# A change to a kernel

A Trainium2 kernel in Tile for eight cores. Each change is traced through the code before it is run; then its result is given, and at the end why.

## The inputs

From the reference program:

~~~python
D_MODEL = 1024
BATCH = 1
SEQ = 256
DEPTH = 2
GRID_W = 64
CTX_LEN = 256
HEAD_DIM = 64
D_MIX = D_MODEL
CONV_CH = D_MIX // 4
NA_HEADS = (3 * D_MIX // 8) // HEAD_DIM
NA_DIM = NA_HEADS * HEAD_DIM
SW_HEADS = (D_MIX - CONV_CH - NA_DIM) // HEAD_DIM
SW_KV_HEADS = 2
SW_DIM = SW_HEADS * HEAD_DIM
SW_KV_DIM = SW_KV_HEADS * HEAD_DIM
CONV_WIDTH = 3
NA_WIN_R = 8
NA_WIN_C = 16
NA_QB = 16
NA_KB = NA_QB + NA_WIN_C
SW_RADIUS = 128
SW_BLOCK = 128
ROPE_THETA = 10000.0
D_FF = 2816
N_EXPERTS = 8
TOP_K = 2
D_FF_EXPERT = 3584
N_DENSE = (DEPTH + 1) // 2
N_MOE = DEPTH // 2
EPS = 1e-6
NEG_INF = -1e30
Q_SPLITS = [CONV_CH, 2 * CONV_CH, 3 * CONV_CH, 3 * CONV_CH + NA_DIM]
KV_OFF = 3 * CONV_CH + NA_DIM + SW_DIM
KV_SPLITS = [NA_DIM, 2 * NA_DIM, 2 * NA_DIM + SW_KV_DIM]
KV_WIDTH = 2 * NA_DIM + 2 * SW_KV_DIM
D_IN = KV_OFF + KV_WIDTH
kernel_name = "hybrid_ctxprefix_conv_natten_swa_moe"
_drawn_inputs = setup_float32
def setup_float32(seed: int = 0) -> dict:
    key = jax.random.key(0)
    ks = iter(jax.random.split(key, 24))
    def nrm(shape, scale):
        return jax.random.normal(next(ks), shape, jnp.float32) * scale
    return {
        'x': nrm((BATCH, SEQ, D_MODEL), 1.0),
        'c': nrm((BATCH, D_MODEL), 1.0),
        'ctx': nrm((BATCH, CTX_LEN, D_MODEL), 1.0),
        'c_ctx': nrm((D_MODEL,), 1.0),
        'w_ada': nrm((DEPTH, D_MODEL, 6 * D_MODEL), 0.5 * D_MODEL ** -0.5),
        'b_ada': nrm((DEPTH, 6 * D_MODEL), 0.02),
        'g_norm1': 1.0 + nrm((DEPTH, D_MODEL), 0.02),
        'g_norm2': 1.0 + nrm((DEPTH, D_MODEL), 0.02),
        'w_in': nrm((DEPTH, D_MODEL, D_IN), D_MODEL ** -0.5),
        'conv_w': nrm((DEPTH, CONV_WIDTH, CONV_CH), CONV_WIDTH ** -0.5),
        'na_rpb': nrm((DEPTH, NA_HEADS, 2 * NA_WIN_R - 1, 2 * NA_WIN_C - 1), 0.1),
        'sw_sink': nrm((DEPTH, SW_HEADS), 0.5),
        'g_mix': 1.0 + nrm((DEPTH, D_MIX), 0.02),
        'w_out': nrm((DEPTH, D_MIX, D_MODEL), D_MIX ** -0.5),
        'ffn_w_gate': nrm((N_DENSE, D_MODEL, D_FF), D_MODEL ** -0.5),
        'ffn_w_up': nrm((N_DENSE, D_MODEL, D_FF), D_MODEL ** -0.5),
        'ffn_w_down': nrm((N_DENSE, D_FF, D_MODEL), D_FF ** -0.5),
        'w_router': nrm((N_MOE, D_MODEL, N_EXPERTS), D_MODEL ** -0.5),
        'moe_w_gate': nrm((N_MOE, N_EXPERTS, D_MODEL, D_FF_EXPERT), D_MODEL ** -0.5),
        'moe_w_up': nrm((N_MOE, N_EXPERTS, D_MODEL, D_FF_EXPERT), D_MODEL ** -0.5),
        'moe_w_down': nrm((N_MOE, N_EXPERTS, D_FF_EXPERT, D_MODEL), D_FF_EXPERT ** -0.5),
        'g_final': 1.0 + nrm((D_MODEL,), 0.02),
    }
def setup_float32(seed=0):
    import zlib
    import numpy as np
    out = dict(_drawn_inputs(seed))
    spreads = {}
    factors = {'g_norm1': 3.727,
     'g_norm2': 3.225,
     'na_rpb': 8.0,
     'sw_sink': 8.0,
     'g_mix': 4.162,
     'g_final': 2.737}
    for name, (base, spread) in spreads.items():
        noise = np.random.default_rng([zlib.crc32(name.encode()), seed]).standard_normal(out[name].shape)
        drawn = base * np.exp(spread * noise) if base else spread * noise
        out[name] = __import__('jax').numpy.asarray(drawn.astype(out[name].dtype))
    for name, factor in factors.items():
        out[name] = (out[name] * factor).astype(out[name].dtype)
    return out
def setup_inputs():
    return {k: jnp.asarray(v).astype(jnp.bfloat16) for k, v in setup_float32(0).items()}
~~~

## The kernel

This version passes the check below. Parts that the changes do not touch are left out, as marked.

~~~python
import numpy as np
import ml_dtypes
import concourse.bass as bass
from concourse import mybir
from contextlib import ExitStack
BF = mybir.dt.bfloat16
F16 = mybir.dt.float16
F32 = mybir.dt.float32
I16 = mybir.dt.int16
I32 = mybir.dt.int32
U32 = mybir.dt.uint32
ALU = mybir.AluOpType
# ... lines 13 to 18 left out
def input_shard_spec():
    return {
# ... lines 21 to 29 left out
        "moe_w_down": (None, None, ALL8, None),
# ... lines 31 to 46 left out
    row = (t // 64).astype(np.float32)[:, None] * inv
# ... lines 48 to 71 left out
    row = np.concatenate([np.arange(512).astype(np.float16).view(np.int16),
                          np.arange(1, 257).astype(ml_dtypes.bfloat16).view(np.int16),
                          np.ones(128, ml_dtypes.bfloat16).view(np.int16),
                          np.tile(np.arange(8), 2).astype(np.float32).view(np.int16)])
    return np.tile(row, (128, 1))
def kernel(tc, ins, outs):
    nc = tc.nc
    V, S, G, T, Q = nc.vector, nc.scalar, nc.gpsimd, nc.tensor, nc.sync
# ... lines 80 to 84 left out
    with ExitStack() as es:
        cp = es.enter_context(tc.sbuf_pool(name="const", bufs=1))
        wk = es.enter_context(tc.sbuf_pool(name="work", bufs=2))
        NW = 11
# ... lines 89 to 93 left out
        def mm():
            return ps("mm", 4)
# ... lines 96 to 99 left out
        def big(shape, dt, name):
            return wk.tile(shape, dt, name=name, tag="ring", bufs=NW)
# ... lines 102 to 111 left out
        def bulk(dst, src, cost=None):
            dma = Q.dma_start(out=dst, in_=src)
            size = cost or int(np.prod(dst.shape)) * 2
            ahead = size
            for other, osize in reversed(chunks):
                ahead += osize
                if ahead > IN_FLIGHT:
                    tc.add_manual_dep(dma.ins, other.ins.name, mybir.DependencyInfo(mybir.DependencyClass.Sync, mybir.DependencyReason.DATA), reason="a short DMA queue in front of the exchanges")
                    break
            chunks.append((dma, size))
            return dma
# ... lines 123 to 125 left out
        Q.dma_start(out=ccb[:, 0:1], in_=ins["c"].rearrange("o p -> p o"))
        S.dma_start(out=ccb[:, 1:2], in_=ins["c_ctx"][:].unsqueeze(1))
        S.preload_act_table_set("natural_log_exp_and_others")
        wada[0, 0] = big([128, 2048], BF, "wada00")
        Q.dma_start(out=wada[0, 0][:], in_=ins["w_ada"][0, :, 0:2048])
        xt[0] = big([128, 2, 1024], BF, "xt0")
        Q.dma_start(out=xt[0][:], in_=ins["x"][0].rearrange("(t p) f -> p t f", p=128))
# ... lines 133 to 136 left out
        S.dma_start(out=rows1[:], in_=ins["b_ada"].rearrange("l (b c) -> (l b) c", c=128))
        rows2 = cp.tile([40, 128], BF, name="rows2")
        S.dma_start(out=rows2[0:16, :], in_=ins["g_norm1"].rearrange("l (b c) -> (l b) c", c=128))
        S.dma_start(out=rows2[16:32, :], in_=ins["g_norm2"].rearrange("l (b c) -> (l b) c", c=128))
        S.dma_start(out=rows2[32:40, :], in_=ins["g_final"].rearrange("(b c) -> b c", c=128))
# ... lines 142 to 144 left out
        V.memset(epst[:], EPS)
        onef = cp.tile([128, 1], F32, name="onef")
        V.memset(onef[:], 1.0)
        onesb = cp.tile([128, 1], BF, name="onesb")
        V.memset(onesb[:], 1.0)
        ones15 = cp.tile([128, 1], BF, name="ones15")
        V.memset(ones15[:], 1.5)
# ... lines 152 to 158 stand in the diff
            V.memset(t_[:, 256:512], 0.0)
        ucv = [cp.tile([32, 258], F16, name=f"ucv{st}") for st in range(2)]
        for st in range(2):
            V.memset(ucv[st][:], 0.0)
        wbank = ps("w", 1)
        def dummy(n):
            for _ in range(n):
                T.matmul(wbank[:], lhsT=zb[:, 0:128], rhs=zb[:], start=True, stop=True)
# ... lines 167 to 176 left out
        cact = cp.tile([128, 2], F16, name="cact")
        V.tensor_tensor(out=cact[:], in0=cex[:], in1=ccb[:], op=ALU.mult)
# ... lines 179 to 181 left out
        def load_rpb(l, eng, after=None):
            for u, (h, blk) in enumerate(((hA, s), (hA, s1), (hB, s))):
# ... lines 184 to 186 left out
                flat = ins["na_rpb"][l].rearrange("h r c -> (h r c)")
                v = flat[bass.ds(off, 1)]
                for j in range(2):
                    ap = bass.AP(tensor=v.tensor, offset=v.offset + 31 * j - 48, ap=[[1, 64], [31, 4], [1, 64]])
                    dma = eng.dma_start(out=f[64 * j:64 * j + 64], in_=ap)
                    if after is not None:
                        tc.add_manual_dep(dma.ins, after.ins.name, mybir.DependencyInfo(mybir.DependencyClass.Sync, mybir.DependencyReason.DATA), reason="the first exchange goes before it on the Pool queue")
# ... lines 194 to 196 left out
        def load_win(l):
            w = win[l] = big([128, 8, 480], BF, f"win{l}")
            src = ins["w_in"][l].rearrange("(k p) c -> p k c", p=128)
            def ld(lo, n, off, mx):
                off = off.with_bounds(min_val=0, max_val=mx)
                if l:
                    bulk(w[:, :, lo:lo + n], src[:, :, bass.ds(off, n)], 4 * 128 * 8 * n)
                else:
                    Q.dma_start(out=w[:, :, lo:lo + n], in_=src[:, :, bass.ds(off, n)])
            ld(WK, 64, 1536 + b * 192 + s * 128 + a * (768 - b * 128 - s * 128), 2368)
            ld(WK + 64, 64, 1600 + b * 192 + a * (704 - b * 128), 2368)
            yield
            ld(WQ, 64, 768 + p * 192 + s * 128, 1472)
            ld(WQ + 64, 64, 832 + p * 192, 1472)
            yield
# ... lines 212 to 215 left out
            yield
# ... lines 217 to 222 left out
        next(w0)
        Q.dma_start(out=xt[1][:], in_=ins["ctx"][0].rearrange("(t p) f -> p t f", p=128))
        next(w0)
        Q.dma_start(out=tab, in_=d_tab[bass.ds(a, 1)].rearrange("o p c -> p (o c)"))
        Q.dma_start(out=mask2[:], in_=d_mask[bass.ds((a * 2 + s).with_bounds(min_val=0, max_val=3), 1)].rearrange("o p (u t) -> p (o u) t", u=2))
        next(w0)
        n_coll = [0]
        def gather(dst, src, rearrange=False):
            n_coll[0] += 1
            with tc.high_priority(), tc.collective(replica_groups=RG, shared_outs=[dst], sems=1, stream=f"s{n_coll[0]}") as cc:
                (r,) = cc.sems
                if rearrange:
                    inc = cc.remote_dma_broadcast_einops(dst, src, remote_sem=r, rearrange="R p S f -> S p R f")
                else:
                    inc = cc.remote_dma_broadcast_einops(dst, src, remote_sem=r, repeat="R p f -> S p R f")
                cc.wait_inc(r, inc, acquire=[dst])
        ada = [cp.tile([128, 48, 2], F32, name=f"ada{l}") for l in range(2)]
        badaT = cp.tile([128, 96], F32, name="badaT")
        colsT = cp.tile([128, 40], F32, name="colsT")
        def ada_mm(pt, lo, i0, i1, wsrc):
            for i in range(i0, i1):
                w_, o_ = wsrc(lo + i)
                T.matmul(pt[:, 2 * i:2 * i + 2], lhsT=w_[:, o_:o_ + 128], rhs=cact[:], start=True, stop=True)
# ... lines 246 to 252 stand in the diff
            n = hi - lo
            red = wk.tile([128, n, 2], F32, name="adared", tag="adared", bufs=1)
            V.tensor_reduce(red[:].rearrange("p n t -> p (n t)"), dst[:].rearrange("p r c -> p c r"), axis=AX.X, op=ALU.add)
            V.tensor_tensor(out=ada[l][:, lo:hi, :], in0=red[:],
                            in1=badaT[:, 48 * l + lo:48 * l + hi].unsqueeze(2).to_broadcast([128, n, 2]), op=ALU.add)
        hold = {}
        dummy(2)
        apt = mm()
        ada_mm(apt, 0, 0, 16, lambda i: (wada[0, 0], i * 128))
        d00 = ada_gather(apt, 16)
        load_rpb(0, G, hold["adasrc"])
# ... lines 264 to 268 left out
        for l in range(2):
            G.dma_start(out=cwb[:, l, :], in_=ins["conv_w"][l, :, bass.ds(pid * 32, 32)].rearrange("w c -> c w"))
        for i, h in ((0, hA), (1, hB)):
            G.dma_start(out=sinkb[:, i, :], in_=ins["sw_sink"][:, bass.ds((h - a * 6).with_bounds(min_val=0, max_val=5), 1)].rearrange("l o -> o l").partition_broadcast(128))
        for i, h in ((0, hA), (1, hB)):
            G.dma_start(out=gmb[64 * i:64 * i + 64, :], in_=ins["g_mix"][:, bass.ds((256 + h * 64).with_bounds(min_val=256, max_val=960), 64)].rearrange("l c -> c l"))
        G.dma_start(out=gmc[:], in_=ins["g_mix"][:, bass.ds(pid * 32, 32)].rearrange("l c -> c l"))
        G.dma_start(out=wrt[:], in_=ins["w_router"][0].rearrange("(k p) e -> p k e", p=128))
# ... lines 277 to 281 left out
        G.tensor_scalar(nsink[:], in0=sinkb[:], scalar1=fsk, scalar2=osk, op0=ALU.mult, op1=ALU.add)
        G.tensor_scalar_mul(nsink[:], nsink[:], -1.0)
        dcw = cp.tile([32, 2, 3, 32], BF, name="dcw")
        for l in range(2):
            for w in range(3):
                G.tensor_scalar(dcw[:, l, w, :], in0=identb[0:32, 0:32], scalar1=cwf[:, l, w:w + 1], scalar2=None, op0=ALU.mult)
        G.tensor_copy(gm[:], gmb[:])
        G.tensor_copy(gmcf[:], gmc[:])
        ident = cp.tile([128, 128], F16, name="ident")
# ... lines 291 to 304 left out
        def sumsq_v(st):
            V.tensor_tensor_reduce(out=junk2, in0=xt[st][:, 0, :], in1=xt[st][:, 0, :], scale=1.0, scalar=0.0, op0=ALU.mult, op1=ALU.add, accum_out=ssx[:, st, 0:1])
        def sumsq_s(st):
            S.activation(junk, xt[st][:, 1, :], ACT.Square, accum_out=ssx[:, st, 1:2])
        def first_diag(st):
            r, _ = rstd(ssx[:, st, :], 2, 1.0 / 1024, f"f{st}")
            d = wk.tile([128, 2, 2, 128], F16, name="fdg", tag="fdg", bufs=1)
            for t in range(2):
                V.tensor_scalar_mul(d[:, t, 0, :], ident[:], r[:, t:t + 1])
            for t in range(2):
                V.scalar_tensor_tensor(d[:, t, 1, :], in0=ident[:], scalar=r[:, t:t + 1], in1=d[:, t, 0, :], op0=ALU.mult, op1=ALU.subtract)
            return d
        def transposes(st, d):
            xTp[st] = [mm() for _ in range(4)]
# ... lines 319 to 322 left out
        def modulate_first(st, on_act=(1, 3, 5, 7)):
            yi = wk.tile([128, 8, 260], I16, name="yfirst", tag=f"yall{st}", bufs=1)
            y = yi[:].bitcast(F16)
            for k in range(8):
                src = xTp[st][k // 2][:, (k % 2) * 256:(k % 2) * 256 + 256]
                if k in on_act:
                    S.activation(y[:, k, 0:256], src, ACT.Identity, scale=aall[:, k, st:st + 1], bias=ada[0][:, k, st:st + 1])
                else:
                    V.tensor_scalar(y[:, k, 0:256], in0=src, scalar1=aall[:, k, st:st + 1], scalar2=ada[0][:, k, st:st + 1], op0=ALU.mult, op1=ALU.add)
# ... lines 332 to 364 left out
        def set_shift(l, j):
            t = shc[l, j] = cp.tile([128, 8, 2], F16, name=f"shc{l}{j}")
            V.tensor_copy(t[:], ada[l][:, 8 * j:8 * j + 8, :])
        def shift_cols(l, j, parts, name):
# ... lines 369 to 373 left out
            for i0, i1 in ((i, j_) for i, j_ in spans([M for _, _, M in parts])):
# ... lines 375 to 377 left out
        def spans(sizes):
            i = 0
            while i < len(sizes):
# ... lines 381 to 383 left out
                yield i, j
# ... lines 385 to 388 left out
        def make_bias(l):
            for u, half in ((0, 0), (1, 1), (2, 0)):
                pt = pst()
                T.matmul(pt[:, 0:256], lhsT=rev, rhs=rpf[l, u][:].rearrange("p r c -> p (r c)"), start=True, stop=True)
                V.scalar_tensor_tensor(bias[l, u][:, 0:256], in0=pt[:, 0:256], scalar=f8, in1=mask2[:, half, :], op0=ALU.mult, op1=ALU.add)
        kT = {}
        vv = {}
        def kv_tiles(l):
            kT[l] = wk.tile([128, 512], F16, name=f"kT{l}", tag="kT", bufs=1)
            vv[l] = wk.tile([128, 4, 128], F16, name=f"vv{l}", tag="vv", bufs=1)
        def proj(l, st, c0, M):
            pt = mm()
# ... lines 401 to 403 left out
        def proj_v(l, st):
            pv = mm()
# ... lines 406 to 409 left out
        def put_v(l, st, pv):
            if l == 0:
                S.copy(vv[l][:, 2 * st:2 * st + 2, :], pv[:, 0:256].rearrange("p (t c) -> p t c", t=2))
            else:
                for t in range(2):
                    V.scalar_tensor_tensor(vv[l][:, 2 * st + t, :], in0=pv[:, t * 128:(t + 1) * 128], scalar=rcol[st][:, t:t + 1], in1=bc["v"][:, st, :], op0=ALU.mult, op1=ALU.add)
        def rope_in(l, pt):
            q16 = wk.tile([128, 256], F16, name="q16", tag="q16", bufs=2)
            if l == 0:
                S.copy(q16[:], pt[:, 0:256])
            else:
                V.tensor_tensor(out=q16[:], in0=pt[:, 0:256], in1=Rb[0][:], op=ALU.mult)
# ... lines 422 to 426 left out
        def rope_sum(q16, pr, outs_, cols=None):
            t1 = wk.tile([128, 256], F32, name="rt1", tag="rt1", bufs=1)
            t2 = wk.tile([128, 256], F32, name="rt2", tag="rt2", bufs=1)
            if cols is None:
                V.tensor_tensor(out=t1[:], in0=q16[:], in1=cos, op=ALU.mult)
                V.tensor_tensor(out=t2[:], in0=pr[:, 0:256], in1=sin, op=ALU.mult)
            else:
                V.scalar_tensor_tensor(t1[:], in0=q16[:], scalar=cols[0], in1=cos, op0=ALU.add, op1=ALU.mult)
                V.scalar_tensor_tensor(t2[:], in0=pr[:, 0:256], scalar=cols[1], in1=sin, op0=ALU.add, op1=ALU.mult)
            for dst, sl in outs_:
                V.tensor_tensor(out=dst, in0=t1[:, sl], in1=t2[:, sl], op=ALU.add)
        def q_tile(st):
            return wk.tile([128, 256], F16, name="qo", tag=f"qo{st}", bufs=1)
        def q_outs(qo):
            return [(qo[:, i * 128:(i + 1) * 128], bass.ds((blk * 128).with_bounds(min_val=0, max_val=128), 128)) for i, blk in ((0, s), (1, s1))]
        def conv_in(l, st, pc):
            e = wk.tile([32, 2, 256], F32, name="cvx", tag=f"snd{st}", bufs=1)
            S.copy(e[:, 0, :], pc[64:96, 0:256])
# ... lines 445 to 451 stand in the diff
                    G.tensor_scalar(t_, in0=t_, scalar1=bc["c"][:, i, st:st + 1], scalar2=None, op0=ALU.add)
                G.tensor_tensor(out=u[:, 1:257], in0=h[:], in1=e[:, 0, :], op=ALU.mult)
            else:
                V.tensor_tensor(out=u[:, 1:257], in0=pc[0:32, 0:256], in1=e[:, 0, :], op=ALU.mult)
            return pc, u, e
# ... lines 457 to 463 stand in the diff
            for hh in range(2):
                V.tensor_scalar_mul(pay[64 + 32 * hh:96 + 32 * hh, 128:256], y[:, 128 * hh:128 * hh + 128], gmcf[:, l:l + 1])
            sq = wk.tile([32, 256], BF, name="cvsq", tag="cvsq", bufs=1)
            S.activation(sq[:], y[:], ACT.Square)
            for t in range(2):
                T.matmul(po[:, 258 + t:259 + t], lhsT=sq[:, t * 128:(t + 1) * 128], rhs=ones15[0:32, :], start=True, stop=True)
        spt = [la_tile(516, F32) for u in range(3)]
# ... lines 471 to 473 left out
        def mixer(l, st, qo, conv, fill):
# ... lines 475 to 479 left out
            pay = payi[:].bitcast(F16)
            po = pss()
            rows = [slice(64, 128) if u == 2 else slice(0, 64) for u in range(3)]
            qc = [slice(128, 256) if u == 1 else slice(0, 128) for u in range(3)]
            pS, P, rs, PT, d = {}, {}, {}, {}, {}
            def scores(u):
                pS[u] = mm()
                T.matmul(pS[u][:, 0:W], lhsT=qo[rows[u], qc[u]], rhs=kT[l][rows[u], k0:k0 + W], start=True, stop=True)
            def soft(u):
# ... lines 489 to 495 stand in the diff
                ri = wk.tile([128, 1], F32, name="ri", tag="ri", bufs=4)
                V.reciprocal(ri[:], rs[u][:])
                d[u] = wk.tile([128, 128], F16, name="dg", tag="dg", bufs=3)
                V.tensor_scalar_mul(d[u][:], ident[:], ri[:])
            def turn(u):
                pT = pst()
                for kt in range(nk):
                    T.matmul(pT[:, kt * 128:(kt + 1) * 128], lhsT=P[u][:, kt * 128:(kt + 1) * 128], rhs=d[u][:], start=True, stop=True)
                PT[u] = wk.tile([128, 512], F16, name="PT", tag="PT", bufs=2)
                S.copy(PT[u][:, 0:W], pT[:, 0:W])
            def values(u):
                for kt in range(nk):
                    T.matmul(po[rows[u], qc[u]], lhsT=vv[l][:, (kt if st == 0 else 2 + kt), rows[u]], rhs=PT[u][:, kt * 128:(kt + 1) * 128], start=kt == 0, stop=kt == nk - 1)
# ... lines 509 to 512 left out
            fill()
# ... lines 514 to 517 left out
            fill()
# ... lines 519 to 526 left out
            S.activation(sq[0:64, :], po[0:64, 0:256], ACT.Square)
            V.tensor_scalar_mul(pay[0:64, 0:256], po[0:64, 0:256], g_[0:64])
            fill()
            values(2)
            conv_out(l, y, pay, po)
            S.activation(sq[64:128, 0:128], po[64:128, 0:128], ACT.Square)
            V.tensor_scalar_mul(pay[64:128, 0:128], po[64:128, 0:128], g_[64:128])
            T.matmul(po[:, 257:258], lhsT=sq[0:64, 128:256], rhs=onesb[0:64, :], start=True, stop=True)
            T.matmul(po[:, 256:257], lhsT=sq[:, 0:128], rhs=onesb[:], start=True, stop=True)
            p32 = payi[:, 256:264].bitcast(F32)
            V.tensor_copy(p32[:, 2:4], po[:, 258:260])
            V.tensor_copy(p32[:, bass.ds(s1, 1)], po[:, 257:258])
            V.tensor_copy(p32[:, bass.ds(s, 1)], po[:, 256:257])
# ... lines 540 to 542 left out
        def load_wout(l):
            w = wout[l]
            src = ins["w_out"][l]
            hv = src[256:1024, :].rearrange("(g h c) f -> c g h f", h=3, c=64)
            for ss in range(2):
                bulk(w[0:64, ss::2, :], hv[:, :, 2 * ss, :], 4 * 64 * 4 * 128)
                bulk(w[64:128, ss::2, :], hv[:, :, 1, :], 4 * 64 * 4 * 128)
        def load_wcv(l):
            for hh in range(2):
                bulk(wcv[64 + 32 * hh:96 + 32 * hh, :, hh, :], ins["w_out"][l, 0:256, :].rearrange("(r c) f -> c r f", c=32), 4 * 32 * 8 * 128)
# ... lines 553 to 559 left out
        def a_own(l, j, gi, name):
            t = cp.tile([128, 2], F32, name=name)
            V.tensor_scalar(t[:], in0=adao[l][:, j, :], scalar1=1.0, scalar2=gcol[:, gi:gi + 1], op0=ALU.add, op1=ALU.mult)
            return t
        def outproj(l, st, mx):
            w = wout[l]
            sv = mx[:, :, 256:264].bitcast(F32)
            ms = wk.tile([128, 3, 2], F32, name="ms", tag="ms", bufs=2)
            V.tensor_reduce(ms[:, 0, :], sv[:, :, 2:4].rearrange("p r c -> p c r"), axis=AX.X, op=ALU.add)
            V.tensor_reduce(ms[:, 1:3, :], sv[:, :, 0:2].rearrange("p (g q) c -> p g c q", g=2), axis=AX.X, op=ALU.add)
            r, _ = rstd(ms[:].rearrange("p g c -> p (g c)"), 6, 1.0 / 384, "o")
            hl = split(r[:], 6, "o")
            m16 = mx[:].bitcast(F16)
            yield
            res = []
            pc = mm()
# ... lines 576 to 595 stand in the diff
                    S.copy(R[:, 512:768], p2[:, 0:256])
            yield
# ... lines 598 to 604 stand in the diff
            yield
        def send_norm(st, acol):
            yi = wk.tile([128, 260], I16, name="ysrc", tag=f"ysrc{st}", bufs=1)
            y = yi[:].bitcast(F16)
            sq = wk.tile([128, 256], BF, name="xsq", tag="xsq", bufs=2)
            S.activation(sq[:], xres[st][:], ACT.Square)
            V.tensor_scalar_mul(y[:, 0:256], xres[st][:], acol)
            pt = pst()
            for t in range(2):
                T.matmul(pt[:, t:t + 1], lhsT=sq[:, t * 128:(t + 1) * 128], rhs=onesb[:], start=True, stop=True)
            V.tensor_copy(yi[:, 256:260].bitcast(F32), pt[:, 0:2])
            yai = wk.tile([128, 8, 260], I16, name="yall", tag=f"yall{st}", bufs=1)
            gather(yai[:], yi[:])
            yy[st] = yai[:].bitcast(F16)
            return yai
        fw = {}
        def load_ffn():
# ... lines 622 to 624 left out
            for nm, key in (("g", "ffn_w_gate"), ("u", "ffn_w_up")):
                for h in range(4):
                    bulk(fw[nm][:, 2 * h:2 * h + 2, :], ins[key][0].rearrange("(k p) f -> p k f", p=128)[:, 2 * h:2 * h + 2, :])
            for m in range(2):
                bulk(fw["d"][:, m, :], ins["ffn_w_down"][0, 128 * m:128 * m + 128, :])
            bulk(fw["d"][0:96, 2, :], ins["ffn_w_down"][0, 256:352, :])
        class Ffn:
            def __init__(self, st, hl):
                self.st, self.hl = st, hl
                self.act = wk.tile([128, 3, 256], F16, name="fact", tag=f"fact{st}", bufs=1)
            def gate_up(self, m):
                st = self.st
                M = 128 if m < 2 else 96
                ig, iu = (m, 2 + m) if m < 2 else (4, 5)
                pg, pu = mm(), mm()
                for pt, w in ((pg, fw["g"]), (pu, fw["u"])):
                    for k in range(8):
                        T.matmul(pt[0:M, 0:256], lhsT=w[:, k, m * 128:m * 128 + M], rhs=yy[st][:, k, 0:256], start=k == 0, stop=k == 7)
                if m == 0:
                    norm_rows(st, self.hl)
                R = Rb[st]
                g_ = wk.tile([128, 256], F32, name="fgn", tag="fgn", bufs=2)
                V.tensor_tensor(out=g_[0:M, :], in0=pg[0:M, 0:256], in1=R[0:M, :], op=ALU.mult)
                e_ = wk.tile([128, 256], F32, name="fex", tag="fex", bufs=2)
# ... lines 649 to 658 stand in the diff
                for f2 in range(4):
                    pd = mm()
                    for ff in range(2):
                        f = 2 * f2 + ff
                        for m in range(3):
                            M = 128 if m < 2 else 96
                            T.matmul(pd[:, ff * 256:ff * 256 + 256], lhsT=fw["d"][0:M, m, f * 128:(f + 1) * 128], rhs=self.act[0:M, m, :], start=m == 0, stop=m == 2)
                    dst = snd[:, 2 * f2:2 * f2 + 2, :].rearrange("p k t -> p (k t)")
                    if f2 % 2:
                        V.tensor_copy(dst, pd[:])
                    else:
                        S.copy(dst, pd[:])
                rcv = wk.tile([128, 8, 256], F16, name="rcv", tag=f"rcv{st}", bufs=1)
                gather(rcv[:], snd[:], rearrange=True)
                self.rcv = rcv
            def reduce(self):
                st = self.st
                pa = mm()
                for r in range(8):
                    T.matmul(pa[:, 0:256], lhsT=ident[:], rhs=self.rcv[:, r, :], start=r == 0, stop=r == 7)
                V.scalar_tensor_tensor(xres[st][:], in0=pa[:, 0:256], scalar=adao[0][:, 5, st:st + 1], in1=xres[st][:], op0=ALU.mult, op1=ALU.add)
        moec = cp.tile([128, 928], I16, name="moec")
        iota0 = moec[:, 0:512].bitcast(F16)
        iota1 = moec[:, 512:768].bitcast(BF)
        onesq = moec[:, 768:896].bitcast(BF)
        iota8 = moec[:, 896:928].bitcast(F32).rearrange("p (t e) -> p t e", t=2)
        ew = {}
        def load_piece(q):
            e, j = divmod(q, 3)
            if j < 2:
                gu = big([128, 4, 896], BF, f"gu{j}")
                for c0, nm in ((0, "moe_w_gate"), (448, "moe_w_up")):
                    src = ins[nm][0, e].rearrange("(k p) f -> p k f", p=128)
                    for h in range(2):
                        bulk(gu[:, 2 * h:2 * h + 2, c0:c0 + 448], src[:, 4 * j + 2 * h:4 * j + 2 * h + 2, :])
                ew[e, j] = gu
            else:
                wd = big([128, 3, 1024], BF, "wd")
                src = ins["moe_w_down"][0, e]
                bulk(wd3[e % NT][0:64, :], src[0:64, :])
                for m in range(3):
                    bulk(wd[:, m, :], src[64 + 128 * m:192 + 128 * m, :])
                ew[e, 2] = wd
        def load_pieces(q0, q1):
            for q in range(q0, min(q1, 24)):
                load_piece(q)
        def small(shape, nm, dt=F32):
            return wk.tile(shape, dt, name=nm, tag=nm, bufs=1)
        class Route:
            pass
        route = Route()
        def route_consts():
# ... lines 711 to 715 left out
            shr = cp.tile([128, 1024], F16, name="shr")
# ... lines 717 to 732 left out
        def send_tok(diag, extra, nm):
            w = 1 + extra
            pi = wk.tile([128, 256 + 4 * w], I16, name="tsrc" + nm, tag="ysrc0", bufs=1)
            y = pi[:].bitcast(F16)
            sq = wk.tile([128, 256], BF, name="xsq", tag="xsq", bufs=2)
            S.activation(sq[:], xres[0][:], ACT.Square)
            pts = [mm(), mm()]
# ... lines 740 to 753 left out
            R, _ = rstd(st[:, :, extra], 2, 1.0 / 1024, nm)
            return ya[:].bitcast(F16), st, R
        def receive_tokens():
            ya, st, R = route.ya, route.st, route.R
# ... lines 758 to 760 left out
            V.tensor_tensor(out=L[:], in0=st[:, :, 0:8], in1=R[:].unsqueeze(2).to_broadcast([128, 2, 8]), op=ALU.mult)
# ... lines 762 to 787 left out
            V.scalar_tensor_tensor(lp[:].rearrange("p t e -> p (t e)"), in0=pq[:, 16:32], scalar=1.0,
                                   in1=sl[:, :, 0:8], op0=ALU.add, op1=ALU.mult)
# ... lines 790 to 792 left out
            h2f = wk.tile([128, 2, 8, 128], F16, name="h2f", tag="mx1", bufs=1)
            h2t = wk.tile([128, 2, 8, 128], BF, name="h2t", tag="snd0", bufs=1)
            for t in range(2):
                S.activation(h2f[:, t], ya[:, :, t * 128:(t + 1) * 128], ACT.Copy, scale=R[:, t:t + 1])
                V.tensor_tensor(out=h2t[:, t], in0=h2f[:, t], in1=route.shr[:].rearrange("p (r c) -> p r c", c=128), op=ALU.add)
            route.h2t = h2t
        def gates():
# ... lines 800 to 807 left out
            V.tensor_tensor(out=g[:, 1, :], in0=g[:, 0, :], in1=ex[:], op=ALU.mult)
            route.g = g
        def combine_matrix():
# ... lines 811 to 814 left out
            for j, e_ in ((0, route.e1), (1, route.e2)):
                m_ = small([128, 2, 8], f"sjm{j}")
                V.tensor_tensor(out=m_[:], in0=ap_[:], in1=e_[:], op=ALU.mult)
                V.tensor_reduce(sj[:, j, :], m_[:], axis=AX.X, op=ALU.add)
            sg = wk.tile([128, 4, 256], F16, name="sg", tag="mx0", bufs=1)
            gt = wk.tile([128, 2, 512], F16, name="gtm", tag="mx1", bufs=1)
            gu_ = wk.tile([128, 512], F16, name="gtu", tag="R", bufs=1)
            for t in range(2):
                V.tensor_scalar(gt[:, t, :], in0=iota0, scalar1=sj[:, 0, t:t + 1], scalar2=g[:, 0, t:t + 1], op0=ALU.is_equal, op1=ALU.mult)
                V.tensor_scalar(gu_[:], in0=iota0, scalar1=sj[:, 1, t:t + 1], scalar2=g[:, 1, t:t + 1], op0=ALU.is_equal, op1=ALU.mult)
# ... lines 825 to 832 left out
        def expert_banks():
            for i in range(6):
                b_ = mm() if i < 4 else pss() if i == 4 else wbank
                T.matmul(b_[:], lhsT=zb[:, 0:128], rhs=zb[:], start=True, stop=True)
                banks.append(b_)
        def experts():
# ... lines 839 to 843 left out
            ysl = lb[:, 0:6144].bitcast(F16).rearrange("p (f c) -> p f c", f=8)
            act2 = [lb[:, 6144 + 1024 * i:7168 + 1024 * i].bitcast(BF).rearrange("p (m c) -> p m c", m=4) for i in range(2)]
            sact = [lb[:, 8192 + 1024 * i:9216 + 1024 * i].bitcast(F16).rearrange("p (m c) -> p m c", m=4) for i in range(2)]
            hgs = [wk.tile([128, 8, 256], BF, name=f"hg{i}", tag=("yall1", "snd1")[i], bufs=1) for i in range(2)]
            rcv = [wk.tile([128, 8, 256], F16, name=f"mrcv{i}", tag=f"rcv{i}", bufs=1) for i in range(2)]
            route.rcv = rcv
            regs = {}
            def prep(e):
                n = nc.values_load(route.cnt[0:1, e:e + 1], engines=[PE_, AC_], min_val=1, max_val=256, skip_runtime_bounds_check_because=why)
                base = nc.values_load(route.cnt[0:1, 8 + e:9 + e], engines=[AC_, DV_], min_val=256 if e == 7 else 0, max_val=512, skip_runtime_bounds_check_because=whyb)
                r1 = T.shape_register(e % 4)
                T.move_shape([r1], [[(1, n)]])
                a1, a2 = S.shape_register(2 * (e % 2)), S.shape_register(2 * (e % 2) + 1)
                S.move_shape([a1], [[(1, n)]])
                S.move_shape([a2], [[(1, n), (256, 2)]])
# ... lines 859 to 865 stand in the diff
                for k2 in range(4):
                    P = pst()[:].rearrange("p (a c) -> p a c", a=2)
                    for kk in range(2):
                        k = 2 * k2 + kk
                        for t in range(2):
                            T.matmul(P[:, kk, :].shape_from_register(r1), lhsT=route.h2t[:, t, k, :], rhs=oh[:, t, :].shape_from_register(r1), start=t == 0, stop=t == 1)
                    S.activation(hg[:, 2 * k2:2 * k2 + 2, :].shape_from_register(a2), P.shape_from_register(a2), ACT.Copy)
            def gate_up(e):
                r1, a1, a2, _ = regs[e]
                gu = (ew[e, 0], ew[e, 1])
                hg, act, s_ = hgs[e % 2], act2[e % 2], sact[e % 2]
                Ps = [b_[:].rearrange("p (a c) -> p a c", a=2) for b_ in banks[0:4]]
                where = [(0, 0), (0, 1), (1, 0), (1, 1), (2, 0), (2, 1), (3, 0)]
                for u, (bk, half) in enumerate(where):
                    for k in range(8):
                        T.matmul(Ps[bk][:, half, :].shape_from_register(r1), lhsT=gu[k // 4][:, k % 4, u * 128:u * 128 + 128], rhs=hg[:, k, :].shape_from_register(r1), start=k == 0, stop=k == 7)
                    if u == 1:
                        S.activation(s_[64:128, 0:2, :].shape_from_register(a2), Ps[0][0:64].shape_from_register(a2), ACT.Silu)
                        S.activation(s_[0:64, 1:3, :].shape_from_register(a2), Ps[0][64:128].shape_from_register(a2), ACT.Silu)
                    if u == 3:
                        S.activation(s_[64:128, 2:4, :].shape_from_register(a2), Ps[1][0:64].shape_from_register(a2), ACT.Silu)
                        S.activation(s_[0:64, 3, :].shape_from_register(a1), Ps[1][64:128, 0, :].shape_from_register(a1), ACT.Silu)
                        V.tensor_tensor(out=act[0:64, 3, :], in0=Ps[1][64:128, 1, :], in1=s_[64:128, 0, :], op=ALU.mult)
                    if u == 5:
                        V.tensor_tensor(out=act[:, 0:2, :], in0=Ps[2], in1=s_[:, 1:3, :], op=ALU.mult)
                    if u == 6:
                        V.tensor_tensor(out=act[:, 2, :], in0=Ps[3][:, 0, :], in1=s_[:, 3, :], op=ALU.mult)
            def down(e):
                r1, a1, a2, base = regs[e]
                wd, w3 = ew[e, 2], wd3[e % NT]
                act = act2[e % 2]
                for f2 in range(4):
                    P = banks[4 + f2 % 2][:].rearrange("p (a c) -> p a c", a=2)
                    for ff in range(2):
                        f = 2 * f2 + ff
                        for i, m in enumerate((3, 0, 1, 2)):
                            w_ = (w3[:] if m == 3 else wd[:, m, :])[:, f * 128:(f + 1) * 128]
                            T.matmul(P[:, ff, :].shape_from_register(r1), lhsT=w_, rhs=act[:, m, :].shape_from_register(r1), start=i == 0, stop=i == 3)
                    dst = ysl[:, 2 * f2:2 * f2 + 2, bass.ds(base, 256)]
                    if f2 % 2:
                        S.copy(dst, P)
                    else:
                        V.tensor_copy(dst, P)
            S.preload_act_table_set("silu_and_others")
            prep(0)
            gather_e(0)
            for e in range(8):
                if e < 7:
                    prep(e + 1)
                gate_up(e)
                if e < 7:
                    gather_e(e + 1)
                load_pieces(NW + 3 * e, NW + 3 * e + 2)
                down(e)
                load_pieces(NW + 3 * e + 2, NW + 3 * e + 3)
                if e == 0:
                    combine_matrix()
                if e >= 6:
                    gather(rcv[e - 6][:], ysl[:, :, 256 * (e - 6):256 * (e - 6) + 256], rearrange=True)
        def finish():
            ysum = wk.tile([128, 4, 128], F16, name="ysum", tag="oacc", bufs=1)
            for h in range(2):
                pt = pst()
                for jj in range(2):
                    for r in range(8):
                        T.matmul(pt[:, jj * 128:(jj + 1) * 128], lhsT=route.rcv[h][:, r, jj * 128:(jj + 1) * 128], rhs=ident[:], start=r == 0, stop=r == 7)
# ... lines 932 to 936 left out
            V.scalar_tensor_tensor(xres[0][:], in0=pa[:, 0:256], scalar=adao[1][:, 5, 0:1], in1=xres[0][:], op0=ALU.mult, op1=ALU.add)
            ya, _, R = send_tok(route.dgf[:], 0, "f")
            ob = wk.tile([128, 2, 8, 128], BF, name="ob", tag="snd1", bufs=1)
            for t in range(2):
                V.tensor_scalar_mul(ob[:, t], ya[:, :, t * 128:(t + 1) * 128], R[:, t:t + 1])
                Q.dma_start(out=out[0, t * 128:(t + 1) * 128, :], in_=ob[:, t].rearrange("p r c -> p (r c)"))
        def filler(*work):
            todo = list(work)
            def fill(n=1):
                for _ in range(n):
                    if todo:
                        todo.pop(0)()
            fill.rest = lambda: fill(len(todo))
            return fill
        def nothing(n=1):
            pass
        kv_tiles(0)
        dummy(4)
# ... lines 955 to 964 left out
        dummy(3)
        transposes(0, d)
        ada_recv(0, 0, 16, d00)
        V.scalar_tensor_tensor(aall[:], in0=ada[0][:, 8:16, :], scalar=1.0, in1=colsT[:, 0:8].unsqueeze(2).to_broadcast([128, 8, 2]), op0=ALU.add, op1=ALU.mult)
# ... lines 969 to 990 left out
        load_wcv(0)
        for i in range(2):
            wada[0, 1 + i] = big([128, 2048], BF, f"wada0{1 + i}")
            for h in range(2):
                bulk(wada[0, 1 + i][:, 1024 * h:1024 * h + 1024], ins["w_ada"][0, :, 2048 * (1 + i) + 1024 * h:2048 * (1 + i) + 1024 * h + 1024])
        load_ffn()
        bulk(moec[:], d_moe[:, :])
# ... lines 998 to 1002 left out
        def ctx_q():
            pq = proj(0, 1, WQ, 128)
            hold["q"] = q_tile(1)
            for dst, sl in q_outs(hold["q"]):
                V.tensor_copy(dst, pq[:, sl])
        def ctx_c():
            hold["c"] = conv_in(0, 1, proj(0, 1, WC, 96))
        def ada01():
            pt = mm()
            ada_mm(pt, 16, 0, 32, lambda i: (wada[0, i // 16], (i % 16) * 128))
            hold["d01"] = ada_gather(pt, 32)
        fill = filler(v_x, v_ctx, lambda: dummy(1))
        mxx = mixer(0, 0, qx, lambda: cvx, fill)
# ... lines 1016 to 1021 left out
        for i in range(2):
            wada[1, i] = big([128, 3072], BF, f"wada1{i}")
            for h in range(4):
                bulk(wada[1, i][:, 768 * h:768 * h + 768], ins["w_ada"][1, :, 3072 * i + 768 * h:3072 * i + 768 * h + 768])
        w1 = load_win(1)
        next(w1)
        next(w1)
        next(w1)
# ... lines 1030 to 1032 left out
        def after_ada01():
            ada_recv(0, 16, 48, hold["d01"])
            set_shift(0, 3)
            own_cols()
            own_ada(0, 2, 6)
            hold["a20"] = a_own(0, 4, 2, "a20")
        def ffn_cols():
            parts = [(fw["g"], 0, 128), (fw["g"], 128, 128), (fw["u"], 0, 128), (fw["u"], 128, 128), (fw["g"], 256, 96), (fw["u"], 256, 96)]
            bc["f"] = shift_cols(0, 3, parts, "bcf")
            bc["nf"] = cp.tile([128, 6, 2], F32, name="bcnf")
            for i0, i1, M in ((0, 4, 128), (4, 6, 96)):
                V.tensor_scalar_mul(bc["nf"][0:M, i0:i1, :], bc["f"][0:M, i0:i1, :], -1.0)
# ... lines 1045 to 1056 left out
            rb = cp.tile([128, 4], F32, name="bcr")
            V.tensor_copy(rb[:], pt[:, 256:260])
            bc["k"] = (t[:, 0, 0:1], rb[:, 0:1])
            bc["q"] = (t[:, 1, 0:1], rb[:, 2:3])
            bc["kc"] = t[:, 0, 1:2]
        def ada1():
            pt = mm()
# ... lines 1064 to 1076 stand in the diff
            V.memset(t_[64:128, :], 0.0)
# ... lines 1078 to 1096 stand in the diff
        set_shift(1, 0)
        own_ada(1, 0, 6)
        a11 = a_own(1, 1, 1, "a11")
        yx = send_norm(0, a11[:, 0:1])
        fc.down()
        load_pieces(7, 10)
        mix_cols()
# ... lines 1104 to 1114 left out
        fc.reduce()
        yc = send_norm(1, a11[:, 1:2])
# ... lines 1117 to 1123 left out
        dummy(6)
        hlc = norm_cols(1, yc, "c1")
# ... lines 1126 to 1128 left out
        V.tensor_tensor(out=kc32[:], in0=pkc[:, 0:256], in1=Rb[1][:], op=ALU.mult)
# ... lines 1130 to 1133 left out
        fill = filler(lambda: dummy(3), lambda: dummy(2), lambda: dummy(2), lambda: dummy(2))
        mxx = mixer(1, 0, qx, lambda: cvx, fill)
        dummy(14)
        for _ in outproj(1, 0, mxx):
            pass
        dummy(6)
        route.ya, route.st, route.R = send_tok(route.da[:], 8, "m")
        expert_banks()
        dummy(6)
# ... lines 1143 to 1146 left out
~~~

## The check

Each version is built for the chip and then run in the instruction-level simulator with its race detector on. The run must end, and the outputs must be finite and agree with the reference within bounds. A version can fail by a data race, a semaphore race, a deadlock, NaN or inf, wrong values, a read of memory that it has not written, or a refusal by the build. The simulator fills memory that was never written with NaN and refuses most reads of bytes that still belong to an earlier tile. Tile gives a tile its slot at its first write; tiles of one tag take their slots in the order in which the code first writes them, while other ready work may be reordered; a deadlock over slots is found when the kernel is built.

## Change 1, to the kernel above

~~~diff
--- before.py
+++ after.py
@@ -152,7 +152,7 @@
         wout = [cp.tile([128, 8, 128], BF, name=f"wout{l}") for l in range(2)]
         wcv = cp.tile([128, 8, 2, 128], BF, name="wcv")
         V.memset(wcv[64:128], 0.0)
-        NT = 4
+        NT = 3
         wd3 = [cp.tile([128, 1024], BF, name=f"wd3{i}") for i in range(NT)]
         bias_pad = [la_tile(512, BF) for _ in range(3)]
         for t_ in bias_pad:
@@ -246,7 +246,7 @@
         def ada_gather(pt, n):
             src = wk.tile([128, 2 * n], F32, name="adasrc", tag="adasrc", bufs=1)
             hold["adasrc"] = V.tensor_copy(src[:], pt[:, 0:2 * n])
-            dst = wk.tile([128, 8, 2 * n], F32, name="adadst", tag="mx1", bufs=1)
+            dst = wk.tile([128, 8, 2 * n], F32, name="adadst", tag="adadst", bufs=1)
             gather(dst[:], src[:])
             return dst
         def ada_recv(l, lo, hi, dst):
@@ -445,7 +445,7 @@
             S.copy(e[:, 1, :], pc[32:64, 0:256])
             u = ucv[st]
             if l:
-                h = wk.tile([32, 256], F32, name="cvh", tag=f"rcv{st}", bufs=1)
+                h = wk.tile([32, 256], F32, name="cvh", tag="cvy1", bufs=1)
                 S.copy(h[:], pc[0:32, 0:256])
                 for t_, i in ((e[:, 0, :], 2), (h[:], 0), (e[:, 1, :], 1)):
                     G.tensor_tensor(out=t_, in0=t_, in1=Rb[st][0:32, :], op=ALU.mult)
@@ -457,7 +457,7 @@
         def conv_taps(l, st, pc, u, e):
             for w in range(3):
                 T.matmul(pc[0:32, 256:512], lhsT=dcw[:, l, w, :], rhs=u[:, w:w + 256], start=w == 0, stop=w == 2)
-            y = wk.tile([32, 256], F32, name="cvy", tag=f"rcv{st}", bufs=1)
+            y = wk.tile([32, 256], F32, name="cvy", tag=f"cvy{st}", bufs=1)
             V.tensor_tensor(out=y[:], in0=pc[0:32, 256:512], in1=e[:, 1, :], op=ALU.mult)
             return y
         def conv_out(l, y, pay, po):
@@ -489,7 +489,7 @@
                 negm = wk.tile([128, 1], F32, name="negm", tag="negm", bufs=4)
                 V.tensor_tensor_reduce(out=spt[u][:, c0:512], in0=pS[u][:, 0:W], in1=bias[l, u] if st == 0 else zb[:, 0:256],
                                        scale=-0.125, scalar=nsink[:, u // 2, l:l + 1], op0=ALU.add, op1=ALU.min, accum_out=negm[:])
-                P[u] = wk.tile([128, 516], F16, name="P", tag="P", bufs=3)
+                P[u] = wk.tile([128, 516], F16, name="P", tag="P", bufs=2)
                 rs[u] = wk.tile([128, 1], F32, name="rs", tag="rs", bufs=4)
                 S.activation(P[u][:, 0:W + 1], spt[u][:, c0:513], ACT.Exp, bias=negm[:], scale=-1.0, accum_out=rs[u][:])
             def diag(u):
@@ -576,20 +576,20 @@
             for half in range(2):
                 for rr in range(8):
                     T.matmul(pc[:, half * 128:half * 128 + 128], lhsT=wcv[64:128, rr, half, :], rhs=m16[64:128, rr, 128:256], start=rr == 0, stop=rr == 7)
-            res.append(pc)
+            res.append(pc[:, 0:256])
             R = wk.tile([128, 768], F32, name="R", tag="R", bufs=1)
             p1 = pst()
             bcast(hl, range(4), p1)
             S.copy(R[:, 0:512], p1[:])
             for g in range(2):
-                po = mm()
+                po = pc[:, 256:512] if g == 0 else mm()
                 for blk in range(2):
                     for i in range(4):
                         rr = 4 * g + i
                         K = 128 if rr % 2 == blk else 64
                         cs = slice(0, 128) if rr % 2 == blk else slice(128, 256)
                         T.matmul(po[:, blk * 128:blk * 128 + 128], lhsT=w[0:K, rr, :], rhs=m16[0:K, rr, cs], start=i == 0, stop=i == 3)
-                res.append(po)
+                res.append(po[:, 0:256])
                 if g == 0:
                     p2 = pst()
                     bcast(hl, range(4, 6), p2)
@@ -598,7 +598,7 @@
             g1 = adao[l][:, 2, st:st + 1]
             m_ = [wk.tile([128, 256], F32, name=f"om{i}", tag=("fgn", "fgn", "fex")[i], bufs=2) for i in range(3)]
             for i in range(3):
-                V.tensor_tensor(out=m_[i][:], in0=res[i][:, 0:256], in1=R[:, 256 * i:256 * i + 256], op=ALU.mult)
+                V.tensor_tensor(out=m_[i][:], in0=res[i], in1=R[:, 256 * i:256 * i + 256], op=ALU.mult)
             V.tensor_tensor(out=m_[0][:], in0=m_[0][:], in1=m_[1][:], op=ALU.add)
             V.scalar_tensor_tensor(xres[st][:], in0=m_[2][:], scalar=g1, in1=xres[st][:], op0=ALU.mult, op1=ALU.add)
             V.scalar_tensor_tensor(xres[st][:], in0=m_[0][:], scalar=g1, in1=xres[st][:], op0=ALU.mult, op1=ALU.add)
@@ -649,10 +649,12 @@
                 S.activation(e_[0:M, :], g_[0:M, :], ACT.Exp, scale=-1.0, bias=bc["nf"][0:M, ig, st:st + 1])
                 S.activation(e_[0:M, :], e_[0:M, :], ACT.Ln, bias=onef[0:M])
                 S.activation(e_[0:M, :], e_[0:M, :], ACT.Exp, scale=-1.0)
-                u_ = wk.tile([128, 256], F32, name="fup", tag="fup", bufs=2)
+                u_ = wk.tile([128, 256], F32, name="fup", tag="fup", bufs=1)
                 V.tensor_tensor(out=u_[0:M, :], in0=pu[0:M, 0:256], in1=R[0:M, :], op=ALU.mult)
+                yield
                 V.scalar_tensor_tensor(g_[0:M, :], in0=g_[0:M, :], scalar=bc["f"][0:M, ig, st:st + 1], in1=e_[0:M, :], op0=ALU.add, op1=ALU.mult)
                 V.scalar_tensor_tensor(self.act[0:M, m, :], in0=u_[0:M, :], scalar=bc["f"][0:M, iu, st:st + 1], in1=g_[0:M, :], op0=ALU.add, op1=ALU.mult)
+                yield
             def down(self):
                 st = self.st
                 snd = wk.tile([128, 8, 256], F16, name="snd", tag=f"snd{st}", bufs=1)
@@ -859,7 +861,7 @@
                 regs[e] = (r1, a1, a2, base)
             def gather_e(e):
                 r1, a1, a2, _ = regs[e]
-                oh = wk.tile([128, 2, 256], BF, name="oh", tag="P", bufs=3)
+                oh = wk.tile([128, 2, 256], BF, name="oh", tag="P", bufs=2)
                 for t in range(2):
                     V.tensor_scalar(oh[:, t, :], in0=iota1, scalar1=route.lp[:, t, e:e + 1], scalar2=None, op0=ALU.is_equal)
                 hg = hgs[e % 2]
@@ -1064,13 +1066,12 @@
             ada_mm(pt, 0, 0, 48, lambda i: (wada[1, i // 24], (i % 24) * 128))
             hold["d1"] = ada_gather(pt, 48)
         ox = outproj(0, 0, mxx)
-        fill = filler(lambda: dummy(3), lambda: next(ox), lambda: next(ox))
+        fill = filler(lambda: dummy(4), lambda: (dummy(1), next(ox)), lambda: (next(ox), after_ada01()))
         mxc = mixer(0, 1, hold["q"], lambda: hold["c"], fill)
-        after_ada01()
-        ffn_cols()
         load_pieces(3, 5)
         next(ox)
         yx = send_norm(0, hold["a20"][:, 0:1])
+        ffn_cols()
         ada1()
         set_sinks(1)
         for t_ in wd3:
@@ -1078,19 +1079,29 @@
         dummy(6)
         hlx = norm_cols(0, yx, "x2")
         fx = Ffn(0, hlx)
-        fx.gate_up(0)
-        for _ in outproj(0, 1, mxc):
+        oc = outproj(0, 1, mxc)
+        g0 = fx.gate_up(0)
+        next(g0)
+        next(oc)
+        next(g0)
+        next(oc)
+        g1_ = fx.gate_up(1)
+        next(oc)
+        yc = send_norm(1, hold["a20"][:, 1:2])
+        next(g1_)
+        next(g1_)
+        load_wcv(1)
+        for _ in fx.gate_up(2):
             pass
-        yc = send_norm(1, hold["a20"][:, 1:2])
-        load_wcv(1)
-        fx.gate_up(1)
-        fx.gate_up(2)
         hlc = norm_cols(1, yc, "c2")
         fc = Ffn(1, hlc)
-        fc.gate_up(0)
+        for _ in fc.gate_up(0):
+            pass
         fx.down()
-        fc.gate_up(1)
-        fc.gate_up(2)
+        for _ in fc.gate_up(1):
+            pass
+        for _ in fc.gate_up(2):
+            pass
         load_pieces(5, 7)
         fx.reduce()
         ada_recv(1, 0, 48, hold["d1"])
~~~

### Trace

1. Hunks in order.
   - `NT` goes from 4 to 3: SBUF tiles `wd3`, index `e % NT`.
   - `adadst` leaves tag `mx1` for its own tag, one buffer.
   - `cvh` moves from `rcv{st}` to `cvy1`.
   - `cvy` moves from `rcv{st}` to `cvy{st}`.
   - `P` goes from 3 to 2 buffers.
   - In `outproj`, the first `po` becomes `pc[:, 256:512]`, the same PSUM bank as `pc`, and `res` now holds APs.
   - `fup` goes from 2 to 1 buffer, and `gate_up` becomes a generator with two yields.
   - `oh` on tag `P` goes from 3 to 2 buffers.
   - The main sequence changes: `after_ada01` runs in the third fill, `ffn_cols` follows `send_norm`, and `outproj(0, 1, mxc)` is interleaved with `gate_up` on stream 0.

2. `NT = 3`. The writer is `bulk(wd3[e % NT][0:64, :], src[0:64, :])` in `load_piece`, run when `e, j = divmod(q, 3)` gives j = 2. The reader is `wd, w3 = ew[e, 2], wd3[e % NT]` in `down(e)`. `NW = 11`, and pieces 0 to 10 are the prefetch. Among them q = 2, 5, 8 write `wd3[0]`, `wd3[1]`, `wd3[2]` for experts 0, 1, 2. Does any later write come before the read of the old contents?
   - e = 0: after `gate_up(0)` and `gather_e(1)`, the code runs `load_pieces(NW + 3 * e, NW + 3 * e + 2)`, that is q = 11 and 12. `divmod(11, 3)` is (3, 2), so the write goes to `wd3[3 % 3]` = `wd3[0]`. `down(0)` comes next and reads `wd3[0]`. With 4 buffers it was `wd3[3]`, untouched until then.
   - e = 2: q = 17 is (5, 2), written to `wd3[2]`; `down(2)` reads `wd3[2]`.
   - e = 4: q = 23 is (7, 2), written to `wd3[1]`; `down(4)` reads `wd3[1]`.
   - e = 5: q starts at 26 and `min(q1, 24)` empties the range. Experts 5, 6, 7 read their own rows.
   
   Experts 0 to 4 therefore use the first 64 down rows of expert e + 3.

3. Could this surface as a race or a hang instead? `wd3` tiles are ordinary `cp.tile` tiles, so tracking follows code order: the DMA of expert 3 is an ordinary write and `down(0)` a later read, ordered by a generated wait. The write depends on no reader of `down(0)`, since that comes later. The manual edges in `bulk` point only to earlier chunks. Piece 11's ring tile takes the slot of piece 0, `gu0` of expert 0, last read by `gate_up(0)`, already issued. No cycle and no unordered pair. The bytes are finite weights that were written. The effect is purely of value.

4. Size of the effect. `for i, m in enumerate((3, 0, 1, 2))` sums four chunks: 64 + 3 · 128 = 448 rows per core and expert. 64 of 448 rows are wrong, one seventh, on every core, for five of eight experts. Replacing one seventh of random terms with independent ones gives a relative error near sqrt(2/7), about 0.53, in those expert outputs. These enter `xres[0]` through `adao[1][:, 5, 0:1]`, and `g_norm2` scaled by 3.225 makes the expert outputs large. This is far above bf16 rounding.

5. `adadst`, tag of one buffer. The tiles are d00 (16), d01 (32), d1 (48 columns), at most 8 · 96 · 4 = 3072 bytes. d00 is read by `ada_recv(0, 0, 16, d00)`. d01 is read by `after_ada01`, now inside the third fill, before `ada1()`. d1 is read last. Reader precedes next writer each time. Closes.

6. Space. Added: 3072 + 1024 (`cvy0`) + 1024 (`cvy1`) = 5120 bytes. Freed: 2048 (`wd3`) + 1056 (`P`, padded to 32 bytes) + 1024 (`fup`) = 4128. The net is 992 bytes; the total cannot be formed from the printed lines.

7. `cvy1` shared by `cvh` and stream 1's `cvy`. In layer 0, `y` of stream 1 is last read by `conv_out` of `mixer(0, 1, ...)`. `cvh` exists only for `if l:`, later, and the only printed layer 1 mixer is stream 0, whose `y` is on `cvy0`. Closes.

8. `P` with 2 buffers. `P[2]` needs `P[0]` released by `turn(0)`. That needs `P[0]`, `d[0]` and a `pst` bank, none of which depends on `soft(2)`. The mixer's calling lines are left out, but no data path leads from `P[2]` back to `turn(0)`. `oh` is released by its own matmuls within `gather_e`. No cycle through the data paths.

9. The shared bank in `outproj`. Does a `start=True` at columns 256 and up harm `pc[:, 0:256]`? The Trainium skill's PSUM page says the first matmul clears written-bits over the whole 2 KiB bank, not data. The two groups for columns 0 to 255 have `stop=rr == 7` behind them before the first `po` group opens, and each `po` group is four consecutive matmuls. No open group loses its bits. Row tiles: the last `wcv` matmul uses rows 64 to 127; the next (g = 0, blk = 0, rr = 0) has K = 128 and overlaps those rows, so the pair is not two disjoint row tiles running side by side. Later K = 64 and K = 128 alternate as before. `po[:, 0:256]` is a legal slice for both forms. Closes.

10. `gate_up` as generator. `g0` gets two `next` calls; the second executes both `scalar_tensor_tensor` lines, so `act` chunk 0 is written. `g1_` also gets two, and the loops over `gate_up(2)` and over stream 1's run out fully. `fx.down()` follows all three of its chunks, and `fc.down()` follows likewise. `fup`: `u_` of g0 is consumed before g1's is written. Closes.

11. Slot order on `fgn`, two buffers: g0's `g_`, g1's `g_`, then `om0`, `om1` in the third `next(oc)`. `om1` needs g1's `g_` released, whose last read comes later in code, at the second `next(g1_)`. Is this a cycle? That read needs `e_`, `u_` and `bc["f"]`, nothing from `oc`. `om2` on `fex` takes g0's `e_` slot. It is the riskiest slot wait, yet its data dependencies are acyclic. PSUM tag `mm`: `pc` and the second `po` hold two banks, g1's `pg` and `pu` take the other two and are read before the yield. It fits 4.

12. Moved calls. `outproj` yields three times; two `next(ox)` run in fills and one after the mixer, the last reading `adao`, set by `own_ada(0, 2, 6)` in the third fill. `hold["a20"]` exists before `send_norm(0, ...)`. `ffn_cols` precedes `gate_up(0)`, the first reader of `bc["nf"]`. Closes.

13. Weighing. The certain fault is step 2: on every schedule `down(0)` to `down(4)` multiply by another expert's 64 rows. It is ordered and finite, so it should appear only at the comparison. The `fgn` wait of step 11 is a lesser possibility of a build-time deadlock. The forecast is wrong values.

Verdict before the run: it gives wrong values (chance of passing: 3 in 100).

### Result

The version failed with a data race.

~~~text
concourse.bass_interp.WorkerRaceCondition: Worker process crashed during simulation: 1 (exit code 1), 2 (exit code 1), 4 (exit code 1), 6 (exit code 1), 7 (exit code 1)
Worker 1 raised bass_rust.PsumBankConflict: PSUM bank conflict (core 0): PE WRITE(ps_mm_818) and the earlier PE WRITE(ps_mm_818) both use PSUM bank 3, partitions 0-31, and nothing orders them: the earlier instruction is PE instruction #568 and engine PE is only synchronized with PE instructions through #518. PSUM collision: two Tensor Engine matmuls from different row tiles (stationary operands at SBUF partitions 64 and 0, tiling mode 64x128) write the same PSUM bank quadrant (partitions 0-127 and 0-127) without ordering. The PE array runs different row tiles of one tiling mode concurrently; o [cut]
Prior Instruction I-834 :  PE Matmult out=[dt.float32@ps_mm_818_set+128:[[512, 128], [1, 128]]] in=[dt.float16@mx_612_set+137144:[[2112, 64], [1, 128]], dt.bfloat16@wcv_134_set+132992:[[2048, 64], [1, 128]]] start_tensor_calc=False stop_tensor_calc=True tile_size=(64, 128) tile_position=(64, 0) ldweights=False  layer=timed_kernel
Current Instruction I-847 :  PE Matmult out=[dt.float32@ps_mm_818_set+256:[[512, 128], [1, 128]]] in=[dt.float16@mx_612_set+392:[[2112, 64], [1, 128]], dt.bfloat16@wout0_132_set+128:[[1024, 64], [1, 128]]] start_tensor_calc=False stop_tensor_calc=False tile_size=(64, 128) tile_position=(0, 0) ldweights=False  layer=timed_kernel
Prior Instruction Traceback:
File "kernel.py", line 1070, in kernel
mxc = mixer(0, 1, hold["q"], lambda: hold["c"], fill)
File "kernel.py", line 529, in mixer
fill()
File "kernel.py", line 950, in fill
todo.pop(0)()
File "kernel.py", line 1069, in <lambda>
fill = filler(l
~~~

## Trying a fix

The message names two unordered PE writes to `ps_mm_818`, bank 3. The prior has offset +128, `wcv` rows from 64, half = 1, rr = 7. The current has offset +256, 64 rows of `wout0` +128 from 0: g = 0, blk = 0, rr = 1. `po = pc[:, 256:512]` puts both in one bank. Step 9 tested only the K = 128 matmul at rr = 0; for the checker it does not order the 64-row pair, and queue order does not suffice across row tiles of one tiling mode. A repair must part the banks. Letting both `po` groups share one bank does so, since their stationary operands all start at partition 0, and `outproj` still takes two banks. Step 2's separate overwrite of `wd3` is mended as well: with `NT = 3`, the `wd3` rows of piece 11 must load after `down(0)`, and likewise for later experts.

~~~diff
--- before.py
+++ after.py
@@ -582,6 +582,7 @@
             bcast(hl, range(4), p1)
             S.copy(R[:, 0:512], p1[:])
+            pw = mm()
             for g in range(2):
-                po = pc[:, 256:512] if g == 0 else mm()
+                po = pw[:, 256 * g:256 * g + 256]
                 for blk in range(2):
                     for i in range(4):
@@ -918,7 +919,6 @@
                 if e < 7:
                     gather_e(e + 1)
-                load_pieces(NW + 3 * e, NW + 3 * e + 2)
                 down(e)
-                load_pieces(NW + 3 * e + 2, NW + 3 * e + 3)
+                load_pieces(NW + 3 * e, NW + 3 * e + 3)
                 if e == 0:
                     combine_matrix()
~~~

Bank `pc` now holds only matmuls from row 64, and `pw` only those from row 0. Each group in `pw` closes before the next opens, so cleared bits harm no sum. Two `mm` banks per `outproj` and the SBUF total stay as they were. Pieces keep their order, and expert e + 3 is still loaded well before its use; its `wd3` write now waits for `down(e)`. The remaining risk is a later fault hidden by the early stop. Chance of passing: 80 in 100.

The patched version passed the check.

The pass confirms that the two banks satisfy the detector; the patched version was not run on a chip. The patch cures both faults, but no run tested either hunk alone. The sentence "A repair must part the banks" was too strict: the rule forbids unordered writes, so ordering the matmuls of the two row tiles would also meet it. It gives up only the sharing of `pc`'s bank and the early issue of the first two pieces of each round, which now wait in the code behind `down(e)`. `NT = 3` and the two banks of `outproj` stay.

## Why change 1 failed

The rule, in the message and on the Trainium skill's PSUM page: different row tiles of one tiling mode may not write one bank and quadrant unordered, even at disjoint columns. Before the change each `po` had its own `mm()` tile. The page measures such collisions on trn2 as error 1004 or silently wrong sums; whether the K = 128 matmul between this pair separates them there is unclear.

The trace in hindsight. Step 9 assumed that a full-height matmul orders the row tiles on either side of it, which the run contradicts for the checker. Its "Later K = 64 and K = 128 alternate as before" is right that the sequence is unchanged, though at the step from blk = 0 to blk = 1 two K = 64 matmuls follow each other. It no longer settled the question, since the bank was no longer separate. Three printed lines showed the pair: `lhsT=wcv[64:128, rr, half, :]`, and `K = 128 if rr % 2 == blk else 64` with `w[0:K, rr, :]`.

The arithmetic of steps 2 to 4 holds: in the failing version `wd3[e % NT]` is overwritten before `down(e)` for e = 0 to 4. That fault never showed in a run, because the race stopped the simulation first, and the patched version loads the rows after `down(e)`. Step 13 ranked the faults without the one that is met earlier.

Step 11 also misread the order, though the failure does not rest on it. `g1_ = fx.gate_up(1)` only creates the generator; its body starts at the first `next(g1_)`, after the third `next(oc)` and `send_norm`. On `fgn` the order is therefore g0's `g_`, `om0`, `om1`, and only then g1's `g_`. So `om1` waits for no read that comes later in the code, and g1's `pg` and `pu` are first written after the last stage of `oc`. The `fgn` wait that step 13 carries as a lesser possibility does not exist. Nor does `om2` of `oc` have to wait for g0's `e_`: `fex` has two buffers, and the tile before `e_` is `om2` of `ox`, whose last read comes earlier.

To carry over. When a change merges two PSUM tiles into one bank, list the start partition and K of every matmul that writes the bank, and compare all pairs of the same tiling mode that write a common quadrant with no ordering between them beyond the queue, not only neighbours. Disjoint columns or an intervening full-height matmul did not satisfy the checker here.
